# A change to a kernel

A Trainium2 kernel in raw Bass. Each change is traced through the code before it is run; then its result is given, and at the end why.

## The inputs

From the reference program:

~~~python
D_MODEL = 1024
BATCH = 1
SEQ = 256
DEPTH = 2
M_HEADS = 4
M_QK = 64
M_V = 128
M_WIDTH = M_HEADS * M_V
CONV_W = 4
A_HEADS = 8
A_HEAD_DIM = 64
A_WIDTH = A_HEADS * A_HEAD_DIM
Q_RANK = 256
KV_RANK = 128
IDX_HEADS = 8
IDX_DIM = 64
TOPK_MAX = 256
R_HEADS = 4
R_QK = 128
R_V = 128
R_WIDTH = R_HEADS * R_V
CHUNK = 128
Q_BLOCK = 128
N_BUCKETS = 32
MAX_DISTANCE = 128
ROPE_BASE = 10000.0
EPS = 1e-6
D_FF = -(((-8 * D_MODEL) // 3) // 256) * 256
IN_SPLITS = (M_HEADS * M_QK, M_HEADS * M_QK, M_WIDTH, M_HEADS, M_HEADS, M_WIDTH,
             Q_RANK, IDX_DIM, IDX_HEADS, KV_RANK,
             R_HEADS * R_QK, R_HEADS * R_QK, R_WIDTH, R_WIDTH,
             D_MODEL, D_MODEL, D_MODEL)
D_IN = sum(IN_SPLITS)
DEPTH_2 = 1
F32 = jnp.float32
PLE_DIM = 256
A_WIDTH_2 = A_HEADS * A_HEAD_DIM
MOBA_BLOCK = 256
MOBA_TOPK = 3
MOBA_QCHUNK = 16
SSD_D_INNER = D_MODEL
SSD_HEAD_DIM = 64
SSD_HEADS = SSD_D_INNER // SSD_HEAD_DIM
SSD_GROUPS = 2
SSD_D_STATE = 128
SSD_CONV = 4
def setup_inputs(seed=0):
    out = dict(first_inputs(seed))
    for name, value in second_inputs(seed + 1).items():
        if name != "x":
            out[name + "_2"] = value
    return out
def setup_inputs(seed=0):
    import zlib
    import numpy as np
    out = dict(_drawn_inputs(seed))
    spreads = {}
    factors = {'m_ibias': 64.0,
     'm_norm_g': 2.814,
     'a_kvnorm_g': 2.682,
     'd_skip_2': 9.285,
     'ssd_norm_g_2': 3.303,
     'b_rg_2': 14.205,
     'b_re_2': 19.499,
     'final_norm_g_2': 8.099,
     'conv_b_2': 2.892,
     'ffn_norm_g_2': 3.348}
    for name, (base, spread) in spreads.items():
        noise = np.random.default_rng([zlib.crc32(name.encode()), seed]).standard_normal(out[name].shape)
        drawn = base * np.exp(spread * noise) if base else spread * noise
        out[name] = jnp.asarray(drawn.astype(out[name].dtype))
    for name, factor in factors.items():
        out[name] = (out[name] * factor).astype(out[name].dtype)
    return out
~~~

## The kernel

This version passes the check below. Parts that the changes do not touch are left out, as marked.

~~~python
import math
from contextlib import ExitStack, contextmanager
import numpy as np
import concourse.bass as bass
from concourse import mybir
F32 = mybir.dt.float32
F32R = mybir.dt.float32r
ALU = mybir.AluOpType
ACT = mybir.ActivationFunctionType
AX = mybir.AxisListType
P = 128
SEQ = 256
TT = SEQ // P
D = 1024
KT = D // P
LAYERS = 2
EPS = 1e-6
QK = 2
QC = 512
# ... lines 20 to 51 left out
C_ID, C_MASK, C_QMASK, C_RET = 0, 128, 384, 512
# ... lines 53 to 57 left out
(S_N1, S_N2, S_NS, S_CW, S_CB, S_DTB, S_AL, S_DS, S_BR, S_SW, S_END) = (
    0, 8, 16, 24, 72, 84, 100, 116, 132, 152, 152 + 8 * 36)
# ... lines 60 to 62 left out
    def up(self, k=1):
        self.n += k
        return self.reg + self.n
    def back(self, k):
        return self.reg + self.n - k
# ... lines 68 to 110 left out
WHOLE = frozenset(s for s, q in enumerate(ORDER) if is_whole(q))
# ... lines 112 to 148 left out
def program(nc, stream, const, small_in, x_in, onehot, relb, scratch, skewed, alibi, gains, p_in, experts, route_tab, blank, xs_rows, y_rows, out, per):
    ctx = ExitStack()
    with ctx:
        def sb(name, shape, dt=F32):
            return ctx.enter_context(nc.sbuf_tensor(name, shape, dt))
        def sem(name):
            return ctx.enter_context(nc.semaphore(name))
        raw = sb("raw", [P, RING, QK * QC])
        w_hi = sb("w_hi", [P, RING, QK * QC], F32R)
        w_lo = sb("w_lo", [P, RING, QK * QC], F32R)
        cst = sb("cst", [P, C_END])
        ident = cst[:, C_ID:C_ID + P]
# ... lines 161 to 165 left out
        small = sb("small", [P, SMALL_END])
        x = sb("x", [P, TT, D])
        hT = sb("hT", [P, 2, KT, SEQ], F32R)
        xn = sb("xn", [P, TT, D])
        bias = sb("bias", [P, HEADS_A, WIN])
        mixT = sb("mixT", [P, 3, 2, 4, SEQ], F32R)
        heT = mixT[:, 0].rearrange("p a k t -> p (a k t)")[:, 0:2 * QK * SEQ].rearrange("p (a k t) -> p a k t", a=2, k=QK)
        logits = sb("logits", [P, HEADS_A, WIN])
        gates = sb("gates", [P, 2, TT, D])
# ... lines 175 to 181 stand in the diff
        rows2 = sb("rows2", [16, 2, SEQ])
        def ar(at, *shape):
            n = int(np.prod(shape))
            v = arena[:, at:at + n]
# ... lines 186 to 192 left out
        gates_flat = gates[:].rearrange("p g t d -> p (g t d)")
# ... lines 194 to 218 left out
        tmpy = mo
# ... lines 220 to 223 left out
        bank = [ctx.enter_context(nc.psum_tensor(f"bank{i}", [P, 512], F32)) for i in range(8)]
        LIN, TR, AB = bank[0:2], bank[2:4], bank[4:8]
# ... lines 226 to 229 left out
        s_lin = sem("lin_full")
        s_la = sem("lin_read_act")
        s_ld = sem("lin_read_dve")
# ... lines 233 to 235 left out
        s_ab = sem("mix_full")
        s_ad = sem("mix_read")
# ... lines 238 to 240 left out
        s_nx = sem("normed")
# ... lines 242 to 262 left out
        s_z = sem("cleared")
# ... lines 264 to 302 left out
        back = [gates[:, 1, t, :] for t in range(TT)] + [logits[:].rearrange("p h w -> p (h w)")[:, 2 * t * D:(2 * t + 1) * D] for t in range(TT)]
# ... lines 304 to 351 left out
        rows = lflat[0:4, 1152:1152 + 5 * SEQ].rearrange("p (a b) -> p a b", b=SEQ)
# ... lines 353 to 358 left out
        def _(sp):
            sp.dma_start(raw[:, 0], stream[0]).then_inc(s_raw[0], 16)
            sp.dma_start(ident, const[:, C_ID:C_ID + P]).then_inc(s_cst, 16)
# ... lines 362 to 474 left out
            for t in range(TT):
                sp.wait_ge(s_x, 2 * (LAYERS + 2) + 1 + t)
                sp.dma_start(out[t * P:(t + 1) * P, :], xn[:, t, :]).then_inc(s_out, 16)
            sp.wait_ge(s_out, 16 * TT)
        @block.tensor
        def _(pe):
            lo, tr, ab = Count(s_lo), Count(s_td), Count(s_ad)
            la, ld, nx, rot = Count(s_la), Count(s_ld), Count(s_nx), Count(s_rot)
# ... lines 483 to 496 left out
            def product(lhs, nk, reader, between=None, feed=None, fed=False, each=None):
                if feed and not fed:
                    transposed(feed[0], KT // 2)
                for k0 in range(0, nk, QK):
                    if feed:
                        if k0 == QK:
                            feed[1]()
                        if 0 < k0 and k0 + QK < nk:
                            transposed(feed[0], QK, k0 + QK)
                        pe.wait_ge(s_td, tr.back(1 if k0 + QK < nk else 0))
                    hi, lw = quarter()
                    for t in range(TT):
                        if k0 == 0:
                            claim(t, reader)
                        for k in range(QK):
                            for n, (a, w) in enumerate(((0, hi), (1, hi), (0, lw))):
                                mm = pe.matmul(LIN[t][:, :], lhs[:, a, k0 + k, t * P:(t + 1) * P], w[:, k, :],
                                               start=(k0 + k == 0 and n == 0), stop=(k0 + k == nk - 1 and n == 2))
                        if t == 0 and k0 + QK == nk:
                            mm.then_inc(s_lin, 1)
                    mm.then_inc(s_used, 1)
                    if between and k0 + QK == nk // 2:
                        between()
                    if each:
                        each(k0 // QK)
# ... lines 522 to 526 left out
            def ab_bank():
                f = ab.up()
                if ab.n > 4:
                    pe.wait_ge(s_ad, f - 4)
                return AB[(ab.n - 1) % 4]
# ... lines 532 to 538 left out
            def scores(b, at, k, q):
                pe.matmul(b[:, at:at + SEQ], k[:, 0:P], q, start=True, stop=True, skip_group_check=True)
                return pe.matmul(b[:, at + SEQ:at + WIN], k[:, P:SEQ], q[:, P:SEQ], start=True, stop=True,
                                 skip_group_check=True)
            def weighted(b, at, n, w, v):
                pe.matmul(b[:, at:at + n], w[:, 0:P], v(0), start=True, stop=True, skip_group_check=True)
                pe.matmul(b[:, at + n:at + 2 * n], w[:, P:SEQ], v(0), start=True, stop=False, skip_group_check=True)
                return pe.matmul(b[:, at + n:at + 2 * n], w[:, SEQ:WIN], v(1), start=False, stop=True,
                                 skip_group_check=True)
# ... lines 548 to 551 left out
            def layer(l):
# ... lines 553 to 558 left out
                def small_by_feature():
                    pe.wait_ge(s_nx, nx.up())
# ... lines 561 to 563 left out
                for i in range(2):
                    hi, lw = quarter()
                    for f in range(4):
                        if f % 2 == 0:
                            claim(f // 2, "act")
                        for k in range(QK):
                            for n, (w, a) in enumerate(((hi, 0), (lw, 0), (hi, 1))):
                                mm = pe.matmul(LIN[f // 2][:, (f % 2) * SEQ:(f % 2 + 1) * SEQ], w[:, k, f * P:(f + 1) * P],
                                               cqT[:, a, k, :], start=(k == 0 and n == 0), stop=(k == QK - 1 and n == 2),
                                               skip_group_check=True)
# ... lines 574 to 576 left out
                def gate_rows():
                    b = tr_bank()
                    for g in range(2):
                        for t in range(TT):
                            mm = pe.transpose(b[0:4, g * SEQ + t * P:g * SEQ + (t + 1) * P], gif[:, t, 4 * g:4 * g + 4], ident)
                    mm.then_inc(s_tr, 1)
                def index_heads(first):
                    for g in range(first, first + 4):
                        b = ab_bank()
                        r = slice(64 * (g % 2), 64 * (g % 2) + 64)
                        pe.matmul(b[:, 0:P], qT[r, 1, g // 2, 0:P], kidxT[r, 0:P], start=True, stop=True,
                                  skip_group_check=True)
                        pe.matmul(b[:, P:WIN], qT[r, 1, g // 2, P:SEQ], kidxT[r, :], start=True, stop=True,
                                  skip_group_check=True).then_inc(s_ab, 1)
                pe.wait_ge(s_td, tr.back(0))
                gate_rows()
                product(hT, KT, "act", between=lambda: index_heads(0))
                index_heads(4)
                def gate_columns():
                    pe.wait_ge(s_nx, nx.up())
                    b = tr_bank()
                    for g, row in enumerate((0, 3)):
                        for t in range(TT):
                            mm = pe.matmul(b[:, 8 * g + 4 * t:8 * g + 4 * t + 4], rows[:, row, t * P:(t + 1) * P],
                                           ident[0:4, 0:4], start=True, stop=True, skip_group_check=True)
                    mm.then_inc(s_tr, 1)
                def rotated(src):
                    def turn():
                        pe.wait_ge(s_rot, rot.up())
                        transposed(lambda t, k: src[:, t, k * P:(k + 1) * P], 4)
                    return turn
# ... lines 608 to 617 stand in the diff
                    scores(ab_bank(), 0, qkT[r, 2 + h // 2, :], qkT[r, h // 2, :]).then_inc(s_ab, 1)
                    return ab.back(0)
                weights = [m_scores(0)]
                for h in range(4):
                    if h < 3:
                        weights.append(m_scores(h + 1))
                    pe.wait_ge(s_ad, weights[h])
                    weighted(ab_bank(), 0, 129, prob[:, h % SLOTS], lambda s: mv[:, s, h, :]).then_inc(s_ab, 1)
                uk = small[:, L_UK:L_UK + 512].rearrange("p (a c) -> p a c", a=4)
                for j in range(4):
                    b = ab_bank()
                    r = slice(64 * (j % 2), 64 * (j % 2) + 64)
                    for i in range(2):
                        pair = 2 * (j // 2) + i
                        mm = pe.matmul(b[:, i * SEQ:(i + 1) * SEQ], uk[r, pair, :], qT[r, 0, pair, :], start=True, stop=True,
                                       skip_group_check=True)
                    mm.then_inc(s_ab, 1)
                product(hT, KT, "act")
                def r_scores(h):
                    scores(ab_bank(), 0, rqT[:, 1, h, :], rqT[:, 0, h, :]).then_inc(s_ab, 1)
                    return ab.back(0)
                pe.wait_ge(s_td, tr.back(0))
                weights = [r_scores(0)]
                for h in range(4):
# ... lines 642 to 644 left out
                    weighted(ab_bank(), 0, P, prob[:, h % SLOTS], lambda s: rv[:, s, h * P:(h + 1) * P]).then_inc(s_ab, 1)
                product(hT, KT, "act")
                pe.wait_ge(s_ad, ab.back(0))
                for h in range(HEADS_A):
                    b = ab_bank()
                    pe.matmul(b[:, 0:P], qlat(h)[:, 0:P], ckvT[:, 0:P], start=True, stop=True, skip_group_check=True)
                    pe.matmul(b[:, P:WIN], qlat(h)[:, P:SEQ], ckvT, start=True, stop=True,
                              skip_group_check=True).then_inc(s_ab, 1)
                def m_by_feature():
                    pe.wait_ge(s_nx, nx.up())
                    transposed(lambda t, k: m_out[:, t, k, 0:P], 4)
                def r_by_feature():
                    pe.wait_ge(s_nx, nx.up())
                    transposed(lambda t, k: r_out[:, t, k * P:(k + 1) * P], 4)
                product(hT, KT, "act", between=m_by_feature)
                pe.wait_ge(s_td, tr.back(0))
                product(mixT[:, 0], 4, "dve", between=r_by_feature)
# ... lines 662 to 665 left out
                product(hT, KT, "act", each=lambda q: values(q - 1) if q else None)
                product(hT, KT, "act", each=lambda q: values(3 + q))
# ... lines 668 to 670 left out
                product(mixT[:, 1], 4, "dve", between=last_head)
                pe.wait_ge(s_ad, ab.back(0))
                product(mixT[:, 2], 4, "dve")
                product(mixT[:, 2], 4, "dve", between=y_by_feature)
# ... lines 675 to 683 stand in the diff
                    down()
                hidden()
                group()
                down(halfway=hidden)
                down(heT_last, between=x_first_half)
# ... lines 689 to 694 left out
            def next_nx():
                pe.wait_ge(s_nx, nx.up())
# ... lines 697 to 699 left out
            def attention(latent):
                held = []
                def turned(h):
                    b = tr_bank()
                    for i in range(3):
                        mm = pe.transpose(b[:, i * P:(i + 1) * P], logits[:, h, i * P:(i + 1) * P], ident)
                    mm.then_inc(s_tr, 1)
                def value(h):
# ... lines 708 to 718 left out
                    pe.matmul(o, v[0], p[:, 0:SEQ], start=True, stop=False, skip_group_check=True)
                    mm = pe.matmul(o[:, P:SEQ], v[1], p[:, SEQ:WIN], start=False, stop=True, skip_group_check=True)
# ... lines 721 to 730 left out
                def out():
# ... lines 732 to 735 left out
                    pe.wait_ge(s_ad, ab.back(0))
                    for j in range(2):
                        b = ab_bank()
                        for h in range(4 * j, 4 * j + 4):
                            mm = pe.matmul(b[64 * (h % 2):64 * (h % 2) + 64, (h // 2 % 2) * SEQ:(h // 2 % 2 + 1) * SEQ],
                                           uv[:, 64 * h:64 * h + 64], qlat(h), start=True, stop=True,
# ... lines 742 to 752 stand in the diff
                for k in range(QK):
                    for t in range(TT):
                        mm = pe.transpose(b[:, k * SEQ + t * P:k * SEQ + (t + 1) * P], he[:, t, k * P:(k + 1) * P], ident)
# ... lines 756 to 762 stand in the diff
                        halfway()
                    hi, lw = quarter()
                    for t in range(TT):
# ... lines 766 to 774 stand in the diff
            def small_product(c0, n, feed=None):
                b = ab_bank()
                w = sw[:].rearrange("p a (k n) -> p a k n", k=KT)
                if feed:
                    transposed(feed[0], KT // 2)
                for k0 in range(0, KT, QK):
# ... lines 781 to 786 left out
                    for k in range(k0, k0 + QK):
                        for i, (wa, a) in enumerate(((0, 0), (1, 0), (0, 1))):
                            mm = pe.matmul(b[0:n, 0:SEQ], w[:, wa, k, c0:c0 + n], hT[:, a, k, :],
                                           start=(k == 0 and i == 0), stop=(k == KT - 1 and i == 2))
                mm.then_inc(s_ab, 1)
            def small_columns(n):
                pe.wait_ge(s_ad, ab.back(0))
                b = ab_bank()
                for t in range(TT):
                    mm = pe.matmul(b[:, t * n:(t + 1) * n], small_rows[0:n, t * P:(t + 1) * P], ident[0:n, 0:n], start=True,
                                   stop=True, skip_group_check=True)
                mm.then_inc(s_ab, 1)
            def second():
                product(hT, KT, "act", feed=(x_cols, lambda: pe.wait_ge(s_x, xr.up())), fed=True)
                pe.wait_ge(s_nx, nx.up())
# ... lines 802 to 815 left out
                def decay_rows():
                    pe.wait_ge(s_nx, nx.up())
# ... lines 818 to 821 left out
                def decay_columns():
                    pe.wait_ge(s_nx, nx.up())
# ... lines 824 to 837 left out
                for g in range(2):
                    scores(ab_bank(), 0, xbcT[2][:, g, :], xbcT[2][:, 2 + g, :]).then_inc(s_ab, 1)
                pe.wait_ge(s_td, tr.back(4))
                for h in range(HEADS_A):
# ... lines 842 to 845 left out
                    pe.matmul(b[:, P:WIN], q[:, P:SEQ], k, start=True, stop=True, skip_group_check=True).then_inc(s_ab, 1)
                for g in range(4):
                    for h in range(4 * g, 4 * g + 4):
                        pe.matmul(ab_bank()[:, 0:SEQ], ident[0:16, h:h + 1].to_broadcast([16, P]), rows2[:, 1, :], start=True,
                                  stop=True).then_inc(s_ab, 1)
                    product(hT, KT, "act")
                    b = ab_bank()
                    if g == 0:
                        pe.wait_ge(s_nx, nx.up())
# ... lines 855 to 858 left out
                step, last = attention(latent=False)
# ... lines 860 to 864 left out
                def yb_first_half():
                    pe.wait_ge(s_nx, nx.up())
# ... lines 867 to 871 left out
                pe.wait_ge(s_ad, ab.back(1))
                product(mixT[:, 2], 4, "dve", between=lambda: pe.wait_ge(s_ad, ab.back(0)))
# ... lines 874 to 883 left out
            def router():
# ... lines 885 to 892 left out
                mm.then_inc(s_ab, 1)
            def choice_counts():
# ... lines 895 to 899 left out
                for i in range(1, 2 * TT):
                    pe.matmul(b[:, 16 * i:64], all_tab, marks[:, 0:64 - 16 * i], start=False, stop=(i == 2 * TT - 1),
                              skip_group_check=True)
                for i in range(2 * TT):
                    mm = pe.matmul(b[:, 64:80], all_tab, marks[:, 16 * i:16 * i + 16], start=(i == 0), stop=(i == 2 * TT - 1),
                                   skip_group_check=True)
                mm.then_inc(s_ab, 1)
# ... lines 907 to 915 left out
            def gate_up(p, g, j, only=None):
                s = gate_up_at(p, g, j)
                n, split = tiles_of(p), s not in WHOLE
                if split:
                    hi, lw = quarter()
# ... lines 921 to 924 left out
                for t in range(n) if only is None else (only,):
# ... lines 926 to 928 left out
                    if (p, g, j) == (-1, 0, 0):
                        pe.wait_ge(s_ld, ld.back(1 - t))
# ... lines 931 to 943 left out
                if only != 0:
                    mm.then_inc(s_used if split else s_whole, 1)
# ... lines 946 to 976 left out
            def expert_down(p, g, n):
# ... lines 978 to 981 left out
                hi, lw = quarter()
                for t in range(tiles_of(p)):
                    for k in range(QK):
                        for i, (a, m) in enumerate(((0, hi), (1, hi), (0, lw))):
                            mm = pe.matmul(AB[2 * t + n][:, :], heT2[:, a, k, t * P:(t + 1) * P], m[:, k, :],
                                           start=(g == 0 and k == 0 and i == 0), stop=(g == 1 and k == 1 and i == 2),
                                           skip_group_check=True)
# ... lines 989 to 1045 left out
            def experts_pe():
# ... lines 1047 to 1061 left out
                pe.wait_ge(s_ad, ab.back(0))
# ... lines 1063 to 1114 left out
        def _(act):
            hi = Count(s_hi)
            used, lin, tr, ab, raws = Count(s_used), Count(s_lin), Count(s_tr), Count(s_ab), [Count(s) for s in s_raw]
# ... lines 1118 to 1120 left out
            counts = [hi, used, lin, tr, ab, *raws, var, arg, ad, rs, la, smc, pos]
            allowed = [FRONT_Q]
            def high():
                if hi.n >= allowed[0]:
                    return
                s = hi.n % RING
                src = raw[:, s, :]
                if hi.n < FRONT_Q:
                    act.wait_ge(s_raw[s], raws[s].up(16))
                else:
                    at = SPLIT_AT[hi.n - FRONT_Q]
                    act.wait_ge(s_slot[at % DEPTH], 16 * (at // DEPTH + 1))
                    src = slot(at)
                if hi.n >= RING:
                    act.wait_ge(s_used, used.up())
                hi.n += 1
                act.activation(w_hi[:, s, :], src, ACT.Copy).then_inc(s_hi, 1)
            def unit(n, read=None, first=None, mid=None, feed=None, fed=False, early=None):
                if feed:
                    dst, gain = feed
                    if not fed:
# ... lines 1142 to 1149 stand in the diff
                else:
                    made = n // 2 if mid else 0
                    for _ in range(made):
                        high()
                    if mid:
                        mid()
                if read is None:
                    for _ in range(n - made):
                        high()
                    pos.up(n)
                    lin.up()
                    return
                for _ in range(n - 1 - made):
                    high()
                if first:
                    first()
                act.wait_ge(s_lin, lin.up())
                read(0).then_inc(s_la, 1)
                act.wait_ge(s_used, pos.up(n))
                read(1).then_inc(s_la, 1)
                high()
# ... lines 1171 to 1173 left out
            def split(dst, nk, gain=None, start=0):
                for k0 in range(start, start + nk, 2):
                    act.wait_ge(s_tr, tr.up())
                    b = TR[(tr.n - 1) % 2]
                    if gain is None:
                        act.activation(dst[:, 0, k0:k0 + 2, :].rearrange("p k t -> p (k t)"), b[:, :], ACT.Copy).then_inc(s_th, 1)
                    else:
                        for k in range(2):
                            i = act.activation(dst[:, 0, k0 + k, :], b[:, k * SEQ:(k + 1) * SEQ], ACT.Copy,
                                               scale=small[:, gain + k0 + k:gain + k0 + k + 1])
                        i.then_inc(s_th, 1)
# ... lines 1185 to 1249 left out
            def attend_latent():
# ... lines 1251 to 1253 left out
                for j in range(2):
                    act.wait_ge(s_ab, ab.up())
                    dst = mixT[:, 2, 0, 2 * j:2 * j + 2, :].rearrange("p k t -> p (k t)")
                    act.activation(dst, AB[ad.n % 4][:, :], ACT.Copy).then_inc(s_th, 1)
                    ad.up()
            def glu(first=None, feed=None, halfway=None, each=None):
# ... lines 1260 to 1270 left out
                act.activation(gbuf[:, 0, :], LIN[0][:, 0:GLU], ACT.Silu, scale=inv(0)).then_inc(s_g, 1)
                act.wait_ge(s_used, pos.up(4))
                act.activation(gbuf[:, 1, :], LIN[1][:, 0:GLU], ACT.Silu, scale=inv(1)).then_inc(s_g, 1)
# ... lines 1274 to 1309 left out
            def second():
# ... lines 1311 to 1330 left out
                unit(4, by_token(0), early=lambda: roots(4), first=lambda: act.wait_ge(s_rs, rs.up()), feed=(hT, S_N1), fed=True)
# ... lines 1332 to 1358 left out
                for j in range(2):
                    act.wait_ge(s_pv, LAYERS * HEADS_A + SSD_HEADS + 4 * (j + 1))
                    dst = mixT[:, 2, 0, 2 * j:2 * j + 2, :].rearrange("p k t -> p (k t)")
                    act.activation(dst, AB[ad.n % 4][:, :], ACT.Copy).then_inc(s_th, 1)
# ... lines 1363 to 1391 left out
            def gated(p, g):
                n, last = tiles_of(p), gate_up_at(p, g, 3)
                ahead(last, 0 if p < 0 else 2 if paired(p) else 6)
                for t in range(n):
                    if n == TT and t == 0:
                        act.wait_ge(s_lin, lin.up())
                    elif last in WHOLE:
                        act.wait_ge(s_whole, whole_before(last + 1))
                    else:
                        act.wait_ge(s_used, split_before(last + 1))
# ... lines 1402 to 1439 left out
            def experts_act():
# ... lines 1441 to 1479 left out
                for n in range(2):
                    act.wait_ge(s_lin, lin.up())
                    act.activation(ple[:, 0, n * 512:(n + 1) * 512], LIN[0][:, :], ACT.Copy).then_inc(s_la, 1)
                    act.wait_ge(s_whole, whole_before(PROJ_AT[n] + 1))
                    act.activation(ple[:, 1, n * 512:(n + 1) * 512], LIN[1][:, :], ACT.Copy).then_inc(s_la, 1)
# ... lines 1485 to 1487 left out
                for i in range(4 * TT):
# ... lines 1489 to 1495 left out
                    act.activation(AB[2 * (i % 2)][:, :], back[c * TT + t][:, h * 512:(h + 1) * 512], ACT.Copy,
# ... lines 1497 to 1503 left out
            split(hT, KT // 2, L_N1)
            for l in range(LAYERS):
                layer(l)
            second()
# ... lines 1508 to 1515 stand in the diff
                    pool.wait_ge(s_hi, r * RING + (i + 1))
                    for j in range(LOW_PARTS):
                        c = slice(j * QK * QC // LOW_PARTS, (j + 1) * QK * QC // LOW_PARTS)
                        part = nc.gpsimd.tensor_tensor(w_lo[:, i, c], raw[:, i, c], w_hi[:, i, c].bitcast(F32), ALU.subtract)
# ... lines 1520 to 1547 left out
        def _(dve):
            lin, pos, tr, th, ab, ad, std, exps, la, ld, g, pv, xr = (
                Count(s_lin), Count(s_used), Count(s_tr), Count(s_th), Count(s_ab), Count(s_ad), Count(s_std),
                Count(s_exp), Count(s_la), Count(s_ld), Count(s_g), Count(s_pv), Count(s_x))
            smc, rs, first = Count(s_sm), Count(s_rs), Count(s_first)
# ... lines 1553 to 1559 stand in the diff
                    return
                dve.wait_ge(s_lin, v)
# ... lines 1562 to 1567 stand in the diff
                return tiny[:, at + i:at + i + 1]
            def squares(v, junk, n, i):
                return dve.tensor_tensor_reduce(junk, v, v, 1.0 / n, 0.0, ALU.mult, ALU.add, tc(0, i))
            def rstd(n, to=32, meanwhile=None):
                v, r, t = (tiny[:, a:a + n] for a in (0, 32, 48))
# ... lines 1573 to 1576 left out
                last = dve.tensor_tensor(tiny[:, to:to + n], r, t, ALU.mult)
                if to == 32:
                    own(last)
                return last
# ... lines 1581 to 1587 left out
            def x_squares():
                for t in range(TT):
                    i = squares(x[:, t, :], xn[:, t, :], D, t)
                own(i)
            def x_stats(gain):
                x_squares()
                split(hT, KT // 2, gain, KT // 2)
                rstd(2, X_INV).then_inc(s_rs, 1)
                dve.wait_ge(s_rs, rs.up())
            def split(dst, nk, gain=None, start=0):
                for k0 in range(start, start + nk, 2):
                    dve.wait_ge(s_th, th.up())
                    tr.up()
                    b = TR[(tr.n - 1) % 2]
                    for k in range(2):
                        hi = dst[:, 0, k0 + k, :].bitcast(F32)
                        bk = b[:, k * SEQ:(k + 1) * SEQ]
                        if gain is None:
                            i = dve.tensor_tensor(dst[:, 1, k0 + k, :], bk, hi, ALU.subtract)
                        else:
                            i = dve.scalar_tensor_tensor(dst[:, 1, k0 + k, :], bk, col(gain, k0 + k), hi, ALU.mult, ALU.subtract)
                    i.then_inc(s_td, 1)
# ... lines 1610 to 1612 left out
            def ab_bank():
                ad.up()
                dve.wait_ge(s_ab, ab.up())
                return AB[(ad.n - 1) % 4]
# ... lines 1617 to 1634 left out
            def small_norms():
# ... lines 1636 to 1659 left out
                i.then_inc(s_nx, 1)
# ... lines 1661 to 1690 left out
            def gate_rows():
                dve.wait_ge(s_b, 32)
                b = tr_bank()
                dve.tensor_copy(rows[:, 0:2, :].rearrange("p a b -> p (a b)"), b[0:4, :]).then_inc(s_td, 1)
# ... lines 1695 to 1699 left out
                dve.tensor_tensor(rows[:, 3, :], rows[:, 1, :], rows[:, 4, :], ALU.add).then_inc(s_nx, 1)
# ... lines 1701 to 1776 left out
            def head_norm(o, gate, meanwhile=None):
# ... lines 1778 to 1787 left out
                dve.tensor_tensor(o, o, heads(gate), ALU.mult).then_inc(s_nx, 1)
# ... lines 1789 to 1798 left out
            def over_sum():
# ... lines 1800 to 1802 left out
                i.then_inc(s_nx, 1)
# ... lines 1804 to 1809 left out
            def attend_latent():
                def latent(j):
                    dve.wait_ge(s_pv, pv.back(HEADS_A - 2 - 2 * j if j == 3 else 1))
                    ad.up()
                    dve.tensor_copy(two_heads(j), AB[(ad.n - 1) % 4][:, :]).then_inc(s_ad, 1)
# ... lines 1815 to 1823 left out
                for j in range(2):
                    dve.wait_ge(s_th, th.up())
                    ab.up()
                    ad.up()
                    dst = mixT[:, 2, 1, 2 * j:2 * j + 2, :].rearrange("p k t -> p (k t)")
                    hi = mixT[:, 2, 0, 2 * j:2 * j + 2, :].rearrange("p k t -> p (k t)").bitcast(F32)
                    dve.tensor_tensor(dst, AB[(ad.n - 1) % 4][:, :], hi, ALU.subtract).then_inc(s_ad, 1)
            def latent_scores():
                for h in range(HEADS_A):
                    b = ab_bank()
# ... lines 1834 to 1852 stand in the diff
                    dve.tensor_tensor(v, LIN[t][:, :], v, ALU.add).then_inc(s_ld, 1)
                    dve.wait_ge(s_ld, ld.up())
                    if t == 1:
                        dve.memset(tc(1003), 0.0).then_inc(s_nx, 1)
                return read
            def glu(scale=None):
                lin.up()
                for t in range(TT):
# ... lines 1861 to 1863 left out
                    ld.up()
                    i = dve.scalar_tensor_tensor(he[:, t, :], LIN[t][:, GLU:2 * GLU], scale(t) if scale else tc(X_INV, t),
                                                 gbuf[:, t, :], ALU.mult, ALU.mult)
                    i.then_inc(s_ld, 1)
            def hidden_low(dst=heT):
# ... lines 1869 to 1873 left out
            def x_back():
                for n in range(2):
                    dve.wait_ge(s_first, first.up())
                    v = x[:, 0, n * 512:(n + 1) * 512]
                    dve.tensor_tensor(v, AB[n][:, :], v, ALU.add)
# ... lines 1879 to 1882 left out
                    dve.tensor_tensor(v, AB[2 + n][:, :], v, ALU.add).then_inc(s_x, 1)
# ... lines 1884 to 1903 left out
            def layer(l):
# ... lines 1905 to 1935 left out
                for j in range(4):
                    b = ab_bank()
# ... lines 1938 to 1949 left out
                head_norm(heads(r_out), rg, meanwhile=latent_scores)
                dve.wait_ge(s_ad, ad.back(0))
                split(mixT[:, 0], 4, L_MN)
                row_stat(ALU.max)
# ... lines 1954 to 1973 stand in the diff
                unit(4, residual(1))
                x_stats(L_N2)
                feed_forward(FF_GROUPS)
            def first_of(v, out, at):
# ... lines 1978 to 1983 left out
            def rows_in(n):
                b = ab_bank()
                dve.tensor_copy(small_rows[0:n], b[0:n, 0:SEQ]).then_inc(s_ad, 1)
            def router_low(first):
                for i in range(first, first + 2):
# ... lines 1989 to 2115 left out
            def rows_back(h):
                for i in range(4 * h, 4 * h + 4):
# ... lines 2118 to 2120 left out
                    dve.tensor_tensor(v, AB[2 * t][:, :], v, ALU.add).then_inc(s_added, 1)
                    dve.wait_ge(s_added, i + 2)
            def outputs_read(p):
# ... lines 2124 to 2132 left out
                if paired(p):
                    dve.tensor_copy(staged(p)[:, 0, 0:512], AB[1][:, :]).then_inc(s_ycopy, 1)
# ... lines 2135 to 2143 left out
            def experts_dve():
# ... lines 2145 to 2181 left out
                split(hT, KT // 2)
                dense_outputs(1)
                dve.memset(tc(1006), 0.0).then_inc(s_x, 1)
                dve.wait_ge(s_x, xr.up(2))
            def second():
                dve.wait_ge(s_sw, 1)
# ... lines 2188 to 2198 stand in the diff
                first_inv = tn(1010, TT, 1).rearrange("p t a -> p (t a)")
                mean_x, mean_xn = tiny[:, 0:2], tiny[:, 2:4]
                own(dve.tensor_scalar(mean_x, mean_x, EPS, None, ALU.add))
                dve.scalar_tensor_tensor(mean_xn, mean_x, EPS, mean_xn, ALU.mult, ALU.add).then_inc(s_var, 1)
# ... lines 2203 to 2206 left out
                for t in range(TT):
                    dve.tensor_scalar(x[:, t, :], xn[:, t, :], first_inv[:, t:t + 1], None, ALU.mult)
                unit(4)
                rows_in(16)
                b = ab_bank()
# ... lines 2212 to 2219 left out
                def step_sizes():
# ... lines 2221 to 2225 left out
                    dve.tensor_tensor(da, dt, tiny[:, 720:736].unsqueeze(1).broadcast_to([P, TT, 16]), ALU.mult).then_inc(s_nx, 1)
# ... lines 2227 to 2258 left out
                dve.tensor_tensor_scan(rows2[:, 1, :], ones[:], rows2[:, 0, :], 0.0, ALU.mult, ALU.add).then_inc(s_nx, 1)
# ... lines 2260 to 2287 left out
                for g in range(4):
# ... lines 2289 to 2296 left out
                    if g == 0:
                        skip = small[:, S_DS:S_DS + 16].unsqueeze(1).broadcast_to([P, TT, 16])
                        dve.tensor_tensor(by_head(yb), by_head(xs), over(skip), ALU.mult)
                        dve.tensor_tensor(by_head(xdt), by_head(xs), over(dt), ALU.mult).then_inc(s_nx, 1)
# ... lines 2301 to 2316 left out
                    src = AB[(ad.n - 1) % 4][:, :].rearrange("p (h t d) -> p t h d", h=4, t=TT)
# ... lines 2318 to 2322 left out
                for j in range(2):
# ... lines 2324 to 2326 left out
                    hi = mixT[:, 2, 0, 2 * j:2 * j + 2, :].rearrange("p k t -> p (k t)").bitcast(F32)
                    dve.tensor_tensor(dst, AB[(ad.n - 1) % 4][:, :], hi, ALU.subtract).then_inc(s_ad, 1)
                gate_z(1)
                rstd(4)
                dve.wait_ge(s_la, la.up(2 * 4))
# ... lines 2332 to 2338 stand in the diff
                    if t == 1:
                        i.then_inc(s_nx, 1)
                unit(2, gated_and_scaled)
# ... lines 2342 to 2355 stand in the diff
                router_low(0)
                unit(4, residual(1))
                experts_dve()
                split(hT, KT // 2, None, KT // 2)
                dve.wait_ge(s_la, la.up(4))
                for n in range(2):
                    for t in range(TT):
# ... lines 2363 to 2366 left out
                        own(squares(x[:, t, cols], xn[:, t, cols], D, 2 * n + t))
# ... lines 2368 to 2370 left out
                for t in range(TT):
                    dve.scalar_tensor_tensor(xn[:, t, :], x[:, t, :], tc(32, t), gain2, ALU.mult, ALU.mult).then_inc(s_x, 1)
            dve.wait_ge(s_z, 2)
# ... lines 2374 to 2514 left out
~~~

## The check

Each version is built for the chip and then run in the instruction-level simulator with its race detector on. The run must end, and the outputs must be finite and agree with the reference within bounds. A version can fail by a data race, a semaphore race, a deadlock, NaN or inf, wrong values, a read of memory that it has not written, or a refusal by the build. The simulator fills memory that was never written with NaN and refuses most reads of bytes that still belong to an earlier tile. The race detector takes semaphore waits and drains, with what follows from them, as order. Queue order serves between TensorE's matmuls and transposes, except in the row-tile case below; on another engine it does not order a compute instruction's write after an earlier compute instruction's read, whatever the distance. It also counts as data races, when nothing orders them, two engines on one PSUM bank and 32-partition quadrant, reads included; two matmuls from different row tiles of one tiling mode into one bank and quadrant; and two Pool instructions in which different Q7 cores both read or both write the same 16 partitions, the cores being counted from each operand's start partition. A wait on an engine's compute instruction covers its earlier compute instructions. Most reads of SBUF or PSUM bytes last written under another tensor's name are refused, padding included.

## Change 1, to the kernel above

~~~diff
--- before.py
+++ after.py
@@ -175,7 +175,6 @@
         arena = sb("arena", [P, 14 * 1024 + 64])
         tiny = sb("tiny", [P, 1024])
         ones = sb("ones", [16, SEQ])
-        zeros = sb("zeros", [16, P], F32R)
         wexp = sb("wexp", [P, SLOTS, WIN])
         prob = sb("prob", [P, SLOTS, WIN])
         sw = sb("sw", [P, 2, 8 * 36], F32R)
@@ -608,10 +607,12 @@
                 product(hT, KT, "act", between=gate_columns)
                 product(hT, KT, "act", between=rotated(rq))
                 product(hT, KT, "act", between=rotated(rk))
-                for h in range(4):
-                    pe.matmul(ab_bank()[:, 0:SEQ], ident[0:4, h:h + 1].to_broadcast([4, P]), rows[:, 2, :], start=True,
-                              stop=True).then_inc(s_ab, 1)
-                product(hT, KT, "act")
+                def decay_row(h):
+                    if h < 4:
+                        pe.matmul(ab_bank()[:, 0:SEQ], ident[0:4, h:h + 1].to_broadcast([4, P]), rows[:, 2, :], start=True,
+                                  stop=True).then_inc(s_ab, 1)
+                decay_row(0)
+                product(hT, KT, "act", each=lambda q: decay_row(q + 1))
                 pe.wait_ge(s_act, acts.up())
                 def m_scores(h):
                     r = slice(64 * (h % 2), 64 * (h % 2) + 64)
@@ -675,9 +676,9 @@
                 product(hT, KT, "dve", feed=(y_cols, next_nx), fed=True)
                 product(hT, KT, "dve", between=x_by_feature)
                 product(hT, KT, "dve", feed=(x_cols, next_nx), fed=True)
-                seed()
                 group(between=lambda: hidden(TT))
-                down()
+                pe.wait_ge(s_ad, ab.back(0))
+                down(first=True)
                 for g in range(FF_GROUPS - 3):
                     hidden()
                     group()
@@ -742,11 +743,6 @@
                                            skip_group_check=True)
                         mm.then_inc(s_ab, 1)
                 return step, out
-            def seed():
-                pe.wait_ge(s_ad, ab.back(0))
-                for b in AB:
-                    pe.matmul(b[:, :], zeros[:], zeros[:, 0:1].to_broadcast([16, QC]), start=True, stop=False,
-                              skip_group_check=True)
             def hidden(later=0):
                 pe.wait_ge(s_ld, ld.back(later))
                 b = tr_bank()
@@ -756,7 +752,7 @@
                 mm.then_inc(s_tr, 1)
             def group(between=None):
                 product(hT, KT, "dve", between=between)
-            def down(hidden_t=heT, halfway=None, between=None):
+            def down(hidden_t=heT, halfway=None, between=None, first=False):
                 pe.wait_ge(s_td, tr.back(0))
                 for n in range(2):
                     if halfway and n:
@@ -766,9 +762,9 @@
                         if between and (n, t) == (1, 1):
                             between()
                         for k in range(QK):
-                            for a, w in ((0, hi), (1, hi), (0, lw)):
+                            for i, (a, w) in enumerate(((0, hi), (1, hi), (0, lw))):
                                 mm = pe.matmul(AB[2 * t + n][:, :], hidden_t[:, a, k, t * P:(t + 1) * P], w[:, k, :],
-                                               start=False, stop=True, skip_group_check=True)
+                                               start=(first and k == 0 and i == 0), stop=True, skip_group_check=True)
                         if between and t == 0:
                             mm.then_inc(s_first, 1)
                     mm.then_inc(s_used, 1)
@@ -1142,8 +1138,8 @@
                         split(dst, KT // 2, gain)
                     high()
                     split(dst, QK, gain, KT // 2)
+                    split(dst, QK, gain, KT // 2 + QK)
                     high()
-                    split(dst, QK, gain, KT // 2 + QK)
                     if early:
                         early()
                     made = 2
@@ -1508,8 +1504,6 @@
         @block.gpsimd
         def _(pool):
             nc.gpsimd.memset(ones[:], 1.0).then_inc(s_z, 1)
-            pool.wait_ge(s_z, 1)
-            nc.gpsimd.tensor_scalar(zeros[:], ones[:, 0:P], 0.0, None, ALU.mult)
             nc.gpsimd.memset(mv[:, :, :, P:P + 1], 1.0).then_inc(s_z, 1)
             with pool.Fori(0, FRONT_Q // RING) as r:
                 for i in range(RING):
@@ -1553,7 +1547,7 @@
             own = Chain(s_ch_d, dve)
             smc.n = -16
             counts = [lin, pos, tr, th, ab, ad, std, exps, la, ld, g, pv, smc, rs, first, own]
-            def unit(n, read=None):
+            def unit(n, read=None, after=None):
                 v = lin.up()
                 if read is None:
                     pos.up(n)
@@ -1562,6 +1556,8 @@
                 read(0)
                 dve.wait_ge(s_used, pos.up(n))
                 read(1)
+                if after:
+                    after()
             def col(at, i=0):
                 return small[:, at + i:at + i + 1]
             def tc(at, i=0):
@@ -1834,19 +1830,26 @@
                     dve.tensor_tensor(logits[:, h, :], b[:, 0:WIN], logits[:, h, :], ALU.add).then_inc(s_ad, 1)
             def two_heads(j):
                 return (qlatA if j < 2 else qlatB)[:, 2 * (j % 2):2 * (j % 2) + 2, :].rearrange("p a t -> p (a t)")
-            def branch(g, n, first=False, last=False):
+            def branch(g, n):
                 def read(t):
                     y, gt = xn[:, t, n * 512:(n + 1) * 512], gates[:, g, t, n * 512:(n + 1) * 512]
-                    if first:
-                        dve.tensor_tensor(y, LIN[t][:, :], gt, ALU.mult).then_inc(s_ld, 1)
-                        ld.up()
-                        return
+                    dve.tensor_tensor(y, LIN[t][:, :], gt, ALU.mult).then_inc(s_ld, 1)
+                    ld.up()
+                return read
+            def added_branch(n_quarters, g, n, last=False):
+                def read(t):
+                    gt = gates[:, g, t, n * 512:(n + 1) * 512]
                     dve.tensor_tensor(tmpy[:, t, :], LIN[t][:, :], gt, ALU.mult).then_inc(s_ld, 1)
-                    dve.wait_ge(s_ld, ld.up())
-                    i = dve.scalar_tensor_tensor(y, tmpy[:, t, :], 1.0, y, ALU.mult, ALU.add)
-                    if last and t == 1:
-                        i.then_inc(s_nx, 1)
-                return read
+                    ld.up()
+                def add():
+                    dve.wait_ge(s_ld, ld.back(0))
+                    for t in range(TT):
+                        y = xn[:, t, n * 512:(n + 1) * 512]
+                        i = dve.scalar_tensor_tensor(y, tmpy[:, t, :], 1.0, y, ALU.mult, ALU.add)
+                    own(i)
+                    if last:
+                        dve.memset(tc(1003), 0.0).then_inc(s_nx, 1)
+                unit(n_quarters, read, add)
             def residual(n):
                 def read(t):
                     v = x[:, t, n * 512:(n + 1) * 512]
@@ -1954,20 +1957,20 @@
                 less_maximum()
                 split(mixT[:, 1], 4, L_RN)
                 dve.wait_ge(s_la, la.up(8))
-                unit(2, branch(0, 0, first=True))
-                unit(2, branch(0, 1, first=True))
+                unit(2, branch(0, 0))
+                unit(2, branch(0, 1))
                 dve.wait_ge(s_exp, exps.up())
                 row_stat(ALU.add)
-                unit(2, branch(1, 0))
+                added_branch(2, 1, 0)
                 over_sum()
                 unit(4)
                 unit(4)
                 attend_latent()
-                unit(2, branch(1, 1))
+                added_branch(2, 1, 1)
                 dve.wait_ge(s_la, la.up(4))
-                unit(2, branch(0, 0, last=True))
+                added_branch(2, 0, 0, last=True)
                 split(hT, KT // 2)
-                unit(2, branch(0, 1, last=True))
+                added_branch(2, 0, 1, last=True)
                 split(hT, KT // 2, None, KT // 2)
                 unit(4, residual(0))
                 split(hT, KT // 2, L_N2)
@@ -2188,11 +2191,10 @@
                 dve.tensor_tensor(sw[:, 1, :], small[:, S_SW:S_END], sw[:, 0, :].bitcast(F32), ALU.subtract).then_inc(s_nx, 1)
                 for t in range(TT):
                     squares(x[:, t, :], xs[:, t, :], D, t)
-                split(hT, QK, S_N1, KT // 2)
+                split(hT, KT // 2, S_N1, KT // 2)
                 for t in range(TT):
                     i = dve.tensor_tensor(xn[:, t, :], x[:, t, :], gain1, ALU.mult)
                 own(i)
-                split(hT, QK, S_N1, KT // 2 + QK)
                 for t in range(TT):
                     i = squares(xn[:, t, :], xdt[:, t, :], D, 2 + t)
                 own(i)
@@ -2332,7 +2334,7 @@
                 def yb_scaled(t, g):
                     v = yb[:, t, g * 512:(g + 1) * 512]
                     return dve.tensor_scalar(v, v, tc(32, 2 * t + g), None, ALU.mult)
-                gated = branch(0, 0, first=True)
+                gated = branch(0, 0)
                 def gated_and_scaled(t):
                     gated(t)
                     i = yb_scaled(t, 0)
@@ -2342,14 +2344,14 @@
                 yb_scaled(0, 1)
                 yb_scaled(1, 1).then_inc(s_nx, 1)
                 split(mixT8, KT // 2, S_NS)
-                unit(2, branch(0, 1, first=True))
+                unit(2, branch(0, 1))
                 split(mixT8, KT // 2, S_NS, KT // 2)
-                unit(4, branch(1, 0, last=True))
+                added_branch(4, 1, 0, last=True)
                 dve.wait_ge(s_th, th.up())
                 tr.up()
                 dve.tensor_copy(pT[:, 1, :], TR[(tr.n - 1) % 2][:, SEQ:2 * SEQ]).then_inc(s_td, 1)
                 split(hT, KT // 2)
-                unit(4, branch(1, 1, last=True))
+                added_branch(4, 1, 1, last=True)
                 split(hT, KT // 2, None, KT // 2)
                 unit(4, residual(0))
                 half_squares(0)
~~~

### Trace

1. Hunks in order.
 - `zeros` tile removed.
 - Four decay-row matmuls move from in front of one product into its `each` hook (AB banks, `s_ab`).
 - `seed()` call removed. A wait on `s_ad` now stands after `group`, then `down(first=True)`.
 - `seed` definition removed.
 - `down` gets `first`, which sets `start` on one matmul per bank.
 - ACT `unit`: the second feed `split` moves above the second `high()`.
 - Pool: the `s_z` wait and the `zeros` write removed.
 - DVE `unit` gets `after`. `branch` keeps only the plain product. `added_branch` writes `tmpy` twice, then adds twice into `xn` (`s_ld`, `s_nx`, `own`, `tc(1003)`).
 - Call sites in `layer` and `second` follow. In `second`, two DVE splits are merged ahead of the `xn` product.

2. `zeros` and Pool. The printed readers of `zeros` were `seed` only; unprinted lines cannot be checked. `s_z` still gets 1 from `memset(ones)` and 1 from `memset(mv...)`, total 2, and `dve.wait_ge(s_z, 2)` needs both. The removed `pool.wait_ge(s_z, 1)` guarded the read of `ones` by the removed instruction. The two remaining memsets touch different tensors.

3. Decay rows. `decay_row(0)` precedes the product. `each(q)` runs with q = k0 // QK = 0, 1, 2, 3, so `decay_row(1)`, `(2)`, `(3)`, and `(4)`, which does nothing. That makes four `s_ab` increments and four `ab_bank()` calls, as before, all before `m_scores(0)`. The bank sequence is therefore unchanged. The matmul goes into AB, while the open accumulation group is in LIN[0] and LIN[1]. The Trainium skill's PSUM page makes `first_mm` clear bits only in the output's own bank, so the LIN sums survive.

4. Could these rows deadlock the product? `decay_row(3)` is issued after quarter 2, so a consumer that waits for it must not itself hold back quarters 0 to 2. ACT feeds them through `high()`. In ACT `unit`, n-1 highs come before `read(0)` and the last one follows the wait for `pos.up(n)`. `high` for index i >= RING waits for one more `s_used`. That last high lines up with a lead of RING quarters at unit entry: quarter p+n-1+RING needs used p+n, just waited for. With that lead the next quarters are already converted when ACT reaches any wait. The value of RING and the ACT and DVE lines of this part are left out. DVE `unit(n)` without `read` waits for nothing. No printed cycle exists.

5. Do the later reads of `rows[:, 2, :]` meet an overwrite? The readers of the rows count `s_ab`, in the same order. A later DVE write behind its fourth bank wait is also behind PE's fourth read. The lines in between are left out; no printed one writes `rows` there.

6. `down(first=True)`. Banks are `AB[2 * t + n]`: (n,t) = (0,0) bank 0, (0,1) bank 2, (1,0) bank 1, (1,1) bank 3. In each, k=0, i=0 has `start=True`; the other five have `start=False`. M is 128 and the width 512, so the start covers all four quadrants and every column; the five others and later `down()` calls add. Without the seed, is each bank started exactly once per layer? Yes: only this call passes `first`, and it is the first `down` of the feed-forward.

7. The wait lost with `seed`. `seed` held `pe.wait_ge(s_ad, ab.back(0))`; the same line now stands before `down(first=True)`. Between them `group(between=lambda: hidden(TT))` uses LIN and, through `hidden`, a TR bank. No AB write escapes the wait. `ab.n` does not move in between, so the value is identical.

8. ACT feed order, now high, split chunk 3, split chunk 4, high. Chunk 4's transposes are issued by PE at k0 = 4, before `quarter()` there. To get there PE needs, besides its LIN claims at k0 = 0 and the wait in `feed[1]()` ahead of chunk 3's transposes, quarters 0 and 1, plus `s_td` back(1) at k0 = 2, which is chunk 2. With the lead of step 4 (even a lead of one plus the one high) both quarters exist. The TR bank of chunk 4 held chunk 2, whose DVE read does not depend on chunk 4. At k0 = 4 PE waits for chunk 3's `s_td`, which ACT split 3 and DVE allow. Quarter 2 then needs no high that waits behind something PE has not issued. No cycle arises.

9. DVE in `second`: `split(hT, KT // 2, S_N1, KT // 2)` waits for two `s_th`, both given by ACT before its `early` roots. So DVE is not waiting on ACT while ACT waits for `s_var`. `xn` is written, `own(i)`, then read by `squares`. Does `own` itself wait? The line `own(dve.tensor_scalar(mean_x, ...))` is followed at once by a reader of `mean_x`, in passing code, so it does. The Vector page warns that same-engine read-after-write is unsafe without such a wait; it is present.

10. `added_branch`. `read(0)` and `read(1)` write `tmpy[:, 0]` and `tmpy[:, 1]`, each increments `s_ld` and counts `ld.up()`. If ld was L, `dve.wait_ge(s_ld, ld.back(0))` waits for L+2, reached only after both. Then two adds read `tmpy` and update disjoint `xn` slices. The first product into `xn` by `branch` only counts `s_ld`, without a wait; its values L+1 and L+2 lie below the later wait, so that read of `y` is covered too.

11. Can the next `tmpy` write overtake the add's read? The detector does not accept queue order for this on DVE. `own(i)` after the second add closes it, and covers the first add as an earlier instruction.

12. The `s_nx` signal. Before, it sat on the t = 1 add; now `memset(tc(1003), 0.0)` carries it, behind `own(i)`, so both adds are complete when PE proceeds. The count is still one per `last` call. `tc(1003)` is also written by `residual`. Two such memsets are separated by an `s_ld` wait on a later DVE instruction (the next `added_branch`, or `residual`'s own `ld.up()` wait), which covers the earlier one. Column 1003 is inside 1024, and not in `tn(1010, ...)` or `tc(1006)`.

13. LIN release: PE's `claim` counts `s_ld`, still one per t after the read of that LIN. Call sites: (2,1,0), (2,1,1), (2,0,0), (2,0,1) in `layer` and (4,1,0), (4,1,1) in `second` keep the unit lengths 2 and 4. `gated(t)` is called with the new `branch(0, 0)` and still counts `ld`.

14. Weighing. No printed line fails. The riskiest new accesses are the `tmpy` overwrite, closed by `own(i)`, and the unseeded AB banks, closed by `start=(first and k == 0 and i == 0)` behind the moved `s_ad` wait. The residual risk lies in the left-out consumers of the decay rows. The forecast is that the version passes.

Verdict before the run: it passes the check (chance of passing: 84 in 100).

### Result

The version passed the check. It also gave the right result on a Trainium2 chip.

## Why change 1 passed

A near version failed with a data race:

~~~text
RaceCondition: Single-core race (core 0)
WRITE(arena) without proper synchronization with prior op READ(arena) which is DVE instruction #308, but this WRITE is only synchronized with DVE instructions through #307.
Prior Instruction I-12604 : DVE TensorScalarPtr wait:S[lin_read_dve]>=8 out=[dt.float32@xn_set+512:[[2048, 128], [1, 512]]] in=[dt.float32@arena_set+8256:[[14400, 128], [1, 512]], 1, dt.float32@xn_set+512:[[2048, 128], [1, 512]]] op0=AluOpType.mult reverse0=False op1=AluOpType.add reverse1=False apply_transpose=False is_tensor_scalar_addr=False is_scalar_tensor_tensor=True is_tensor_tensor_scan=False negate_second_output=False 
[cut]
~~~

From that version to this one:

~~~diff
--- before.py
+++ after.py
@@ -1847,6 +1847,7 @@
                         y = xn[:, t, n * 512:(n + 1) * 512]
                         i = dve.scalar_tensor_tensor(y, tmpy[:, t, :], 1.0, y, ALU.mult, ALU.add)
+                    own(i)
                     if last:
-                        i.then_inc(s_nx, 1)
+                        dve.memset(tc(1003), 0.0).then_inc(s_nx, 1)
                 unit(n_quarters, read, add)
             def residual(n):
~~~

`added_branch` now stages both products in `tmpy` and then runs both adds. The next call's `read(0)` overwrites `tmpy[:, 0, :]`. The easiest break is that overwrite against the earlier add's read; `own(i)` closes it, since its completion covers the add before it too.

The near version lacked that line. Its message names a `TensorScalarPtr` that reads `arena` with `wait:S[lin_read_dve]>=8` and writes `xn` at +512. That is the t = 0 add of `added_branch(2, 1, 1)` in the first layer: two `branch` calls and two `added_branch` calls give 8 increments. The writer is cut; likely it is the first product of `added_branch(2, 0, 0, last=True)`. The wait for 8 reaches only the t = 1 product, #307, while the add is #308. The check's rule, that queue order outside TensorE does not order a write after an earlier read, decides it.

The old code was protected by its interleaving: `dve.wait_ge(s_ld, ld.up())` after the t = 1 product also covered the t = 0 add, and the wait after the next t = 0 product covered the t = 1 add. With `own(i)` in place, `s_nx` comes from `dve.memset(tc(1003), 0.0)`, issued after it.

The trace in hindsight. The forecast was right. Step 11 decided it, naming the overwrite and `own(i)`, which the near version's message confirms. One slip: step 1 says "Four decay-row matmuls move" into the `each` hook; three move, since `decay_row(0)` stays in front of the product, as step 3 has it. Recounted and sound: six matmuls per bank with one start, four `decay_row` banks, chunk 4 at k0 = 4, two increments of `s_ld` per call. Steps 4 and 8 assumed the lead of RING quarters, step 5 rested on left-out DVE lines, step 13 on the left-out `claim`, and steps 9, 11 and 12 on inferring that `own` waits. For this version, the pass settles the doubts about deadlock and the rows in the simulator; the chip run gave the right result.

To carry over. When interleaved write, wait, read steps on VectorE are batched into writes, one wait, then reads, check that a completion wait still covers the last reads before the next call overwrites the scratch. The wait that covered the writes does not reach the reads behind it.
